# A change to a kernel

A Trainium2 kernel in raw Bass. Each change is traced through the code before it is run; then its result is given, and at the end why.

## The inputs

From the reference program:

~~~python
D_MODEL = 1024
BATCH = 1
SEQ = 256
DEPTH = 1
DEC_BATCH = 8
DEC_SEQ = 4
PAST_LEN = 2048
PAGE_SIZE = 128
A_HEADS = 8
A_HEAD_DIM = 64
A_WIDTH = A_HEADS * A_HEAD_DIM
DILATED = ((128, 1), (512, 4), (2048, 16))
WIN_MAX = max(w for w, _ in DILATED)
QB = 128
POOL_WINDOWS = (2, 4, 8, 16)
POOL_GROUPS = len(POOL_WINDOWS)
B_WIDTH = D_MODEL - A_WIDTH
POOL_GROUP_DIM = B_WIDTH // POOL_GROUPS
POOL_STATE = max(POOL_WINDOWS) - 1
MIX_IN = 3 * A_WIDTH + B_WIDTH
MIX_OUT = A_WIDTH + B_WIDTH
N_MEM = 256
X_HEADS = 4
X_HEAD_DIM = D_MODEL // X_HEADS
X_WIDTH = X_HEADS * X_HEAD_DIM
N_EXPERTS = 32
TOP_K = 4
D_FF = D_MODEL
SWIGLU_LIMIT = 7.0
SWIGLU_ALPHA = 1.702
MOE_BLOCK = 128
N_BUCKETS = 32
REL_MAX_DIST = WIN_MAX
RMS_EPS = 1e-6
NEG = -1e30
kernel_name = 'hybrid_dilated_pool_moe_decode_step'
_drawn_inputs = setup_inputs
def setup_inputs(seed: int = 0) -> dict:
    key = jax.random.key(seed)
    ks = iter(jax.random.split(key, 32))
    def nrm(shape, scale=1.0):
        return jax.random.normal(next(ks), shape, jnp.float32) * scale
    def gain(shape):
        return 1.0 + nrm(shape, 0.05)
    lb = min(WIN_MAX, PAST_LEN)
    return {
        'x_prompt': nrm((BATCH, SEQ, D_MODEL)),
        'x_sample': nrm((DEC_BATCH, DEC_SEQ, D_MODEL)),
        'cache_k_win': nrm((DEPTH, DEC_BATCH, lb, A_HEADS, A_HEAD_DIM)),
        'cache_v_win': nrm((DEPTH, DEC_BATCH, lb, A_HEADS, A_HEAD_DIM)),
        'state_pool': nrm((DEPTH, DEC_BATCH, POOL_STATE, B_WIDTH)),
        'cache_mem_k': nrm((DEPTH, DEC_BATCH, N_MEM, X_HEADS, X_HEAD_DIM)),
        'cache_mem_v': nrm((DEPTH, DEC_BATCH, N_MEM, X_HEADS, X_HEAD_DIM)),
        'mem_prompt': nrm((BATCH, N_MEM, D_MODEL)),
        'rel_bias': nrm((N_BUCKETS, A_HEADS), 0.5),
        'g_mix': gain((DEPTH, D_MODEL)),
        'w_in': nrm((DEPTH, D_MODEL, MIX_IN), D_MODEL ** -0.5),
        'w_pool': nrm((DEPTH, POOL_GROUPS, POOL_GROUP_DIM, POOL_GROUP_DIM), POOL_GROUP_DIM ** -0.5),
        'pool_scale': gain((DEPTH, B_WIDTH)),
        'w_out': nrm((DEPTH, MIX_OUT, D_MODEL), MIX_OUT ** -0.5),
        'g_mem': gain((DEPTH, D_MODEL)),
        'g_x': gain((DEPTH, D_MODEL)),
        'w_xq': nrm((DEPTH, D_MODEL, X_WIDTH), D_MODEL ** -0.5),
        'w_xk': nrm((DEPTH, D_MODEL, X_WIDTH), D_MODEL ** -0.5),
        'w_xv': nrm((DEPTH, D_MODEL, X_WIDTH), D_MODEL ** -0.5),
        'w_xo': nrm((DEPTH, X_WIDTH, D_MODEL), X_WIDTH ** -0.5),
        'g_ff': gain((DEPTH, D_MODEL)),
        'w_router': nrm((DEPTH, D_MODEL, N_EXPERTS), D_MODEL ** -0.5),
        'b_router': nrm((DEPTH, N_EXPERTS), 0.01),
        'w_gate_up': nrm((DEPTH, N_EXPERTS, D_MODEL, 2 * D_FF), D_MODEL ** -0.5),
        'b_gate_up': nrm((DEPTH, N_EXPERTS, 2 * D_FF), 0.01),
        'w_down': nrm((DEPTH, N_EXPERTS, D_FF, D_MODEL), D_FF ** -0.5),
        'b_down': nrm((DEPTH, N_EXPERTS, D_MODEL), 0.01),
        'g_final': gain((D_MODEL,)),
    }
def setup_inputs(seed=0):
    import zlib
    import numpy as np
    out = dict(_drawn_inputs(seed))
    spreads = {}
    factors = {'g_x': 3.142, 'b_gate_up': 8.0, 'b_down': 8.0}
    for name, (base, spread) in spreads.items():
        noise = np.random.default_rng([zlib.crc32(name.encode()), seed]).standard_normal(out[name].shape)
        drawn = base * np.exp(spread * noise) if base else spread * noise
        out[name] = __import__('jax').numpy.asarray(drawn.astype(out[name].dtype))
    for name, factor in factors.items():
        out[name] = (out[name] * factor).astype(out[name].dtype)
    return out
~~~

## The kernel

This version passes the check below. Parts that the changes do not touch are left out, as marked.

~~~python
import math
from contextlib import ExitStack
import concourse.bass as bass
import numpy as np
from concourse import mybir
P = 128
D = 1024
KC = D // P
SEQ, DEC_B, DEC_T = 256, 8, 4
NS = DEC_B * DEC_T
T = SEQ + NS
TOK = [(0, P), (P, P), (SEQ, NS)]
PAST = 2048
HEADS, HD = 8, 64
AW = HEADS * HD
# ... lines 16 to 25 left out
NEG = -1e30
EPS = 1e-6
BUCKETS = 32
TOEP = 384
# ... lines 30 to 41 left out
def constants():
    dist = 255 - np.arange(TOEP)
    count = (dist <= 128).astype(int) + (dist % 4 == 0) + (dist % 16 == 0)
    ok = (dist >= 0) & (count > 0)
    toep = bias_rows(dist, np.where(ok, np.log(np.maximum(count, 1)), NEG))
# ... lines 47 to 55 left out
    qb, qt = np.arange(NS)[None, :] // DEC_T, np.arange(NS)[None, :] % DEC_T
    fresh_mask = np.where((kb == qb) & (kt <= qt), np.where(kt == qt, math.log(3.0), 0.0), NEG)
# ... lines 58 to 67 left out
    return {
        "c_diag": diag,
        "c_xdiag": xdiag,
        "c_bias": np.concatenate([toep] + window + fresh, 1).astype(np.float32),
        "c_fresh": fresh_mask.astype(np.float32),
        "c_first": np.tile(first.reshape(1, 64), (P, 1)).astype(np.float32),
        "c_ident": np.eye(P, dtype=np.float32),
# ... lines 75 to 79 left out
def build(nc, i, o):
# ... lines 81 to 84 left out
    with ctx:
        def sb(name, shape, dt=f32):
            return ctx.enter_context(nc.sbuf_tensor(name, shape, dt))
        def sem(name):
            return ctx.enter_context(nc.semaphore(name))
        toep_dram = nc.dram_tensor("toep_dram", (HEADS, TOEP), f32, kind="Internal").ap()
# ... lines 91 to 100 left out
        ident = sb("ident", [P, P])
# ... lines 102 to 136 left out
        cb = mkTf[0:33, 0:TOEP + 10 * P]
        rb = mkTf[0:33, 1300:1308]
# ... lines 139 to 141 left out
        before = mkTf[:, 256:384]
# ... lines 143 to 148 left out
        toep_sb = att[0:HEADS, 8000:8000 + TOEP]
# ... lines 150 to 152 left out
        bsw = sb("bsw", [P, 3, DEC_T, HEADS])
        bfr = sb("bfr", [NS, DEC_B, DEC_T, HEADS])
        pp = sb("pp", [P, 4, DEC_T, HEADS])
        pr = sb("pr", [P, 4, DEC_T, HEADS])
# ... lines 157 to 211 left out
        bank = [ctx.enter_context(nc.psum_tensor(f"bank{b}", [P, 512], f32)) for b in range(8)]
        sx_bank = bank[7]
        jobs = []
        def add(*name):
            jobs.append(name)
        for t in range(3):
            for h in range(2):
                add("tr1", t, h)
        add("toep")
        for c in range(4):
            add("u", c)
        for c in range(3):
            add("qkv", 0, c)
        add("state"), add("qkv", 2)
        add("utp"), add("uts"), add("trq", 2), add("trk", 2), add("fresh", 0), add("fresh", 1), add("trq", 0), add("trk", 0)
        for c in range(3):
            add("qkv", 1, c)
# ... lines 229 to 235 stand in the diff
        FILL = {(b, lot): [] for b in range(DEC_B) for lot in range(2)}
        for t in range(2):
            for h in range(2):
                FILL[0, t].append(("trm", t, h))
        for n, (t, h) in enumerate([(0, 0), (0, 1), (1, 0), (1, 1)]):
            FILL[1 + n // 2, n % 2].append(("mk", t, h))
            FILL[3, n // 2].append(("trmk", t, h))
            FILL[3 + n, 1].append(("mv", t, h))
        for lot in range(2):
            for f in FILL[0, lot]:
                add(*f)
# ... lines 247 to 255 stand in the diff
                add(*f)
            add("qb", b, 3), add("o", b - 1), add("s", b, 0), add("s", b, 1)
# ... lines 258 to 265 stand in the diff
        add("pvt", DEC_B - 2), add("o", DEC_B - 1), add("out", 0, 0), add("out", 0, 1), add("pv", DEC_B - 1)
        add("out", 1, 0), add("out", 1, 1), add("pvt", DEC_B - 1), add("out", 2)
        for b in range(2):
            for m in range(2):
                add("trck", b, m, 0), add("trck", b, m, 1)
        for t in range(3):
            add("tr2", t, 0), add("tr2", t, 1)
        for c in range(8):
            add("xq", c)
        XUNITS = [(hp, qt) for hp in range(2) for qt in range(2)]
        CROSS = [("keys", 2), ("scores", 1), ("xs", 0), ("keys", 3), ("scores", 2), ("xs", 1), ("xpt", 0), ("keys", 4), ("scores", 3),
                 ("xo_", 0), ("keys", 5), ("scores", 4), ("xs", 2), ("xpt", 1), ("keys", 6), ("scores", 5), ("xo_", 1), ("keys", 7),
                 ("scores", 6), ("xs", 3), ("scores", 7), ("xpt", 2), ("xo_", 2)]
        for kind, n in CROSS:
            if kind == "keys":
                for m in range(2):
                    add("trck", n, m, 0), add("trck", n, m, 1)
            elif kind != "scores":
                add(kind, n)
        add("xpts"), add("xpt", 3), add("xo_", 3)
        for g in range(2):
            for h in range(2):
                add("pvx", g, h)
        for g in range(2):
# ... lines 290 to 296 stand in the diff
        bank_free = [sem(f"bank_free{b}") for b in range(TURN)]
        def place(name):
            n = number[name]
            return n % TURN, n // TURN
        def take(pe, *name):
            b, use = place(name)
            if use:
                pe.wait_ge(bank_free[b], use)
            return bank[b], bank_full[b]
        def product(eng, *name):
            b, use = place(name)
            eng.wait_ge(bank_full[b], use + 1)
            return bank[b], bank_free[b]
        def read_out(eng, *name):
            b, use = place(name)
            eng.wait_ge(bank_free[b], use + 1)
        loaded = {}
        def load(eng, name, out, in_):
            eng.dma_start(out, in_).then_inc(loaded[name], 16)
        for n in ("x0", "x1", "x2", "rel", "cbias", "cfresh", "cfirst", "ident", "before", "iota", "gcol", "wr",
                  "state", "wpool", "pscale", "toep", "mem", "expert", "diag", "xdiag", "braw0", "braw1", "braw2", "brow", "bdn",
# ... lines 318 to 328 left out
        late_k, late_v = sem("late_k"), sem("late_v")
# ... lines 330 to 365 left out
        most_in = sem("most_in")
        stored = {n: sem(f"stored_{n}") for n in ("copies", "kv", "pool", "mk", "mv", "y")}
        dve_done = sem("dve_done")
        act_done = sem("act_done")
        pool_done = sem("pool_done")
        onehot_in, pick_in, xe_in, xg_full, gc_in, uc_in, gu_in, sg_in, a_in, at_full, at_in, y_read = (
            sem(n) for n in ("onehot_in", "pick_in", "xe_in", "xg_full", "gc_in", "uc_in", "gu_in", "sg_in", "a_in", "at_full",
                             "at_in", "y_read"))
        gated_in, back_full, back_in, z_full, z_read = (sem(n) for n in ("gated_in", "back_full", "back_in", "z_full", "z_read"))
        xsum = sem("xsum")
        tall = sem("tall")
        hparts_in = sem("hparts_in")
        scale_in = sem("scale_in")
        rows_in = sem("rows_in")
        early_sum = sem("early_sum")
        early_root = sem("early_root")
        bf_in = sem("bf_in")
        left_in = sem("left_in")
        gt_full, gt_in = sem("gt_full"), sem("gt_in")
        fin = sem("fin")
        bank_g, bank_u, bank_t, bank_b, bank_y = bank[0:5]
        bank_z, bank_x = bank[5:7], bank[7]
        ROUTED = (0, 2, 1)
        BACK = [(0, 0), (2, None), (0, 1), (1, 0), (1, 1)]
        LAST = (2, 0, 1)
        KEEP = PAST - DEC_T
        pieces = []
        for b in range(DEC_B):
            for src, dst in (("cache_k_win", "k_win_sample"), ("cache_v_win", "v_win_sample")):
                for h in range(2):
                    pieces.append(tuple(ap.rearrange("s h d -> (s h d)").rearrange("(c j a n) -> c a j n", c=2, a=16, j=8)[h]
                                        for ap in (o[dst][0, b, 0:KEEP], i[src][0, b, DEC_T:PAST])))
        w_in = i["w_in"][0].rearrange("(k p) n -> k p n", p=P)
        def wch(name):
            return i[name][0].rearrange("(k p) n -> k p n", p=P)
# ... lines 401 to 411 stand in the diff
            load(sp, "gcol", gcol[:, :, :], i["g_all"])
            load(sp, "rel", rb[0:BUCKETS, :], i["rel_bias"])
            load(sp, "cbias", cb[:, 0:TOEP + 6 * P + 4 * NS], i["c_bias"])
            for k in range(KC):
                sp.dma_start(wide[:, k, :], w_in[k]).then_inc(wide_in[k], 16)
            load(sp, "cfresh", fmask[:, :], i["c_fresh"])
            load(sp, "state", state, i["state_pool"][0].rearrange("b s d -> (b s) d"))
            load(sp, "cfirst", bs, i["c_first"])
            load(sp, "wpool", wpool, i["w_pool"][0].rearrange("g c e -> c g e"))
            load(sp, "pscale", pscale[:, :], i["pool_scale_col"])
            load(sp, "iota", iota[:, :], i["c_iota"])
            def copy(n):
                for _ in range(n):
                    dst, src = pieces.pop(0)
                    sp.dma_start(dst, src).then_inc(stored["copies"], 16)
# ... lines 427 to 429 left out
            def slim_round(r):
# ... lines 431 to 434 left out
                for n, k in enumerate(LEAVES if r == 3 else range(KC)):
# ... lines 436 to 453 left out
            load(sp, "mem", hn[:, 0:2, :], i["mem_prompt"][0].rearrange("(p t) d -> p t d", p=P))
            load(sp, "diag", own, i["c_diag"])
            load(sp, "anti", anti, i["c_anti"])
            copy(COPIES.pop(0))
            sp.wait_ge(toep_out, 16)
            sp.wait_ge(squares, 5)
            skew = bass.AP(toep_dram.tensor, 0, [[1, P], [TOEP, HEADS], [1, SEQ]])
            load(sp, "toep", bias, skew)
            slim_first(range(6))
            copy(COPIES.pop(0))
            sp.wait_ge(w_read, 3)
            window(kwin[1], i["cache_k_win"], 1, k_in[1])
            sp.wait_ge(w_read, 5)
            window(kwin[0], i["cache_k_win"], 2, k_in[0])
            sp.wait_ge(w_read, 7)
            window(vwin, i["cache_v_win"], 0, v_in)
            sp.wait_ge(scored, 1)
            slim_first(range(6, KC))
            copy(COPIES.pop(0))
            for b in range(1, DEC_B):
                if 1 < b < DEC_B - 1:
                    sp.wait_ge(scored, b)
# ... lines 476 to 486 stand in the diff
                sp.dma_start(dst, i[name][0, b].rearrange("(p m) h d -> p m (h d)", p=P)).then_inc(s, 16)
            for b in range(4):
                cache_mem(cmem[b], "cache_mem_k", b, ck_in[b])
            copy(COPIES.pop(0))
            slim_round(3)
            bb, use = place(("pvt", DEC_B - 1))
            sp.wait_ge(bank_full[bb], use + 1)
            for b in range(4):
                cache_mem(cmem[4 + b], "cache_mem_v", b, cv_in[b])
            for s in range(3):
                load(sp, f"braw{s}", braw[32 * s:32 * s + 32, :], i["b_gate_up"][0])
            bb, use = place(("tr2", 1, 1))
            sp.wait_ge(bank_full[bb], use + 1)
            load(sp, "xdiag", xown, i["c_xdiag"])
            for b in range(4, DEC_B):
# ... lines 502 to 504 left out
                if b == 5:
                    copy(COPIES.pop(0))
# ... lines 507 to 511 left out
            copy(COPIES.pop(0))
            b, use = place(("xo_", 3))
            sp.wait_ge(bank_full[b], use + 1)
            load(sp, "before", before, i["c_before"])
            load(sp, "wr", wr, i["w_router"][0].rearrange("(p k) n -> p k n", k=KC))
            copy(COPIES.pop(0))
            b, use = place(("pvxt", 1))
            sp.wait_ge(bank_full[b], use + 1)
            load(sp, "bdn", bdn, i["b_down"][0])
            load(sp, "brow", brow, bass.AP(i["b_router"].tensor, 0, [[0, P], [1, EXPERTS]]))
            load(sp, "expert", expert1, i["c_expert"])
            sp.wait_ge(stored["mv"], 16)
            load(sp, "gfin", gfin, i["g_final_rows"])
# ... lines 525 to 530 left out
            def step0():
# ... lines 532 to 534 left out
                copy(COPIES.pop(0))
# ... lines 536 to 546 left out
            copy(len(pieces))
# ... lines 548 to 555 left out
            for c, t in enumerate(LAST):
# ... lines 557 to 563 left out
        def _(pool):
# ... lines 565 to 576 left out
            read_out(pool, "toep")
# ... lines 578 to 636 left out
                    pool.wait_ge(bf_in, 2 * part + h + 1)
                    src = hn[:, 1, c] if part == 0 else rest[:, c]
                    nc.gpsimd.tensor_tensor(rest[:, c], src, hparts[1][:, part, c], ALU.subtract).then_inc(left_in, 1)
            pool.wait_ge(left_in, 4)
            pool.wait_ge(stored["kv"], 64)
            pool.wait_ge(stored["pool"], 48)
            pool.wait_ge(stored["mk"], 16)
            pool.wait_ge(stored["mv"], 16)
        @block.scalar
        def _(act):
            A = nc.scalar.activation
            step = [0]
            def link(ins):
                step[0] += 1
                ins.then_inc(act_done, 1)
                act.wait_ge(act_done, step[0])
# ... lines 653 to 660 stand in the diff
                n = TOK[t][1]
                act.wait_ge(loaded[f"x{t}"], 16)
                root(t, n, x[0:n, t, :], hn[0:n, t, :])
            def rows_out(t):
                for c in range(3):
                    ps, s = product(act, "qkv", t, c)
                    A(qkvn[:, c, t, :], ps[:, :], ACT.Copy, scale=stat[:, 28 + t:29 + t] if c == 0 else stat[:, t:t + 1]).then_inc(s, 1)
            ps, s = product(act, "toep")
            A(toep_sb, ps[0:HEADS, 0:TOEP], ACT.Copy).then_inc(s, 1)
            act.wait_ge(loaded["mem"], 16)
            for t in range(2):
                root(3 + t, P, hn[:, t, :], att[:, 9024:10048])
            act.wait_ge(rooted, 1)
            rows_out(0)
            ps, s = product(act, "state")
# ... lines 676 to 680 left out
            def late_keys(b):
                act.wait_ge(k_in[b % 2], 64 * (b // 2 + 1))
                if b:
                    late_rows(kwin[b % 2][:, 8, :], kwin[b % 2], late_k)
                else:
                    late_rows(late_first, near_first, late_k)
            def late_values(b):
                act.wait_ge(v_in, 64 * (b + 1))
                late_rows(vwin[:, 8, :], vwin, late_v)
# ... lines 690 to 717 left out
            def unit_pt(u):
                w = 2 * P * (UNITS[u][1] + 1)
                ps, s = product(act, "pt", u)
# ... lines 721 to 725 left out
            def fill(name):
                kind, t, h = name
                ps, s = product(act, *name)
                if kind == "trm":
# ... lines 730 to 733 left out
                elif kind == "mk":
                    A(hn[:, t, 512 * h:512 * h + 512], ps[:, :], ACT.Copy, scale=stat[:, 3 + t:4 + t]).then_inc(s, 1)
                elif kind == "trmk":
# ... lines 737 to 777 left out
            for t, (t0, n) in enumerate(TOK):
# ... lines 779 to 807 left out
            for kind, n in CROSS:
                if kind == "keys":
                    act.wait_ge(xs_part, n - 1)
                    keys_in(n)
                elif kind == "xs":
                    prompt_exp(n)
                elif kind == "xpt":
# ... lines 815 to 818 left out
                elif kind == "xo_":
# ... lines 820 to 833 left out
            read_out(act, "xo", 0, 0), read_out(act, "xo", 0, 1)
            root(16, P, x[:, 0, :], hn[:, 0, :])
            read_out(act, "xo", 2)
# ... lines 837 to 845 left out
            read_out(act, "xo", 1, 1)
            A(hn[:, 1, 512:D], x[:, 1, 512:D], ACT.Square, accum_out=meansq[:, 17:18]).then_inc(early_sum, 1)
            read_out(act, "xo", 1, 0)
# ... lines 849 to 862 left out
            for t, (t0, n) in enumerate(TOK):
# ... lines 864 to 890 left out
            for c, t in enumerate(LAST):
# ... lines 892 to 895 left out
        def _(dve):
# ... lines 897 to 902 left out
            def inverse_root(col, n, count):
                dve.wait_ge(squares, count)
# ... lines 905 to 911 left out
            def norm(col, n, src, dst, count):
                inverse_root(col, n, count)
# ... lines 914 to 924 left out
            V.memset(rb[32:33, :], 1.0).then_inc(rb_rep, 1)
# ... lines 926 to 928 left out
            for t in range(2):
# ... lines 930 to 933 left out
                ins = V.tensor_scalar(rdiag[:, t, :], ident[:, :], stat[:, t:t + 1], None, ALU.mult)
# ... lines 935 to 937 left out
            V.tensor_copy(bsw[:, 0:2, :, :], sx_bank[:, 256:272].rearrange("p (k h) -> p k h", h=HEADS).unsqueeze(2).broadcast_to([P, 2, DEC_T, HEADS]))
            V.tensor_copy(bsw[:, 2, :, :], sx_bank[:, 272:304].rearrange("p (t h) -> p t h", h=HEADS))
            dve.wait_ge(loaded["cfresh"], 16)
            for b in range(DEC_B):
                ins = V.tensor_tensor(bfr[:, b, :, :], sx_bank[0:NS, 304:336].rearrange("p (t h) -> p t h", h=HEADS),
                                      fmask[:, 4 * b:4 * b + 4].unsqueeze(2).broadcast_to([NS, DEC_T, HEADS]), ALU.add)
# ... lines 944 to 954 left out
            for g, w in enumerate(POOLW):
# ... lines 956 to 971 left out
            for c in range(3):
                V.tensor_copy(rowsel[NS * c:NS * c + NS, :], ident[NS * c:NS * c + NS, NS * c:NS * c + NS])
# ... lines 974 to 980 left out
            def logits(u):
                hp, qt = UNITS[u]
                nk = P * (qt + 1)
                if u >= 2:
                    b_, use = place(("pt", u - 2))
# ... lines 986 to 1009 left out
            def shares(b):
                dve.wait_ge(zall, b + 1)
                link(V.reciprocal(zz, zz))
                V.tensor_tensor(pr[:, :, :, :].rearrange("p k t h -> p k (t h)"), pr[:, :, :, :].rearrange("p k t h -> p k (t h)"),
                                zz.unsqueeze(1).broadcast_to([P, 4, 32]), ALU.mult).then_inc(prob, 1)
            def keep(b):
                if b:
                    b_, use = place(("pvt", b - 1))
                    dve.wait_ge(bank_full[b_], use + 1)
                else:
                    dve.wait_ge(loaded["diag"], 16)
                ps, s = product(dve, "pv", b)
                V.tensor_tensor(kept, ps[:, :], own[:, 0:AW], ALU.mult).then_inc(s, 1)
            def row(b, t):
                kw, pd = kwin[b % 2], prod if b else prod_first
                ps, s = product(dve, "qb", b, t)
# ... lines 1026 to 1039 stand in the diff
            def largest_score(b):
                s = S_[b % 2]
                link(V.tensor_tensor(s, s, bsw[:, :, :, :], ALU.add))
                link(V.tensor_reduce(mx, s.rearrange("p k t h -> p (t h) k"), AX.X, ALU.max))
                V.tensor_tensor(mx[0:NS, :], mx[0:NS, :], bfr[:, b, :, :].rearrange("p t h -> p (t h)"), ALU.max).then_inc(scored, 1)
            for h in range(2):
                ps, s = product(dve, "fresh", h)
                dst = bfr[:, :, :, :].rearrange("p b t (c h) -> p h c (b t)", h=2)[:, h]
                V.tensor_tensor(dst, dst, ps[0:NS, 0:128].rearrange("p (c q) -> p c q", q=NS), ALU.add).then_inc(s, 1)
            for t in range(2):
# ... lines 1050 to 1055 stand in the diff
                read_out(dve, "fresh", h)
            largest_score(0)
# ... lines 1058 to 1063 stand in the diff
                if b > 1:
# ... lines 1065 to 1070 stand in the diff
                        dve.wait_ge(expd, 2)
                        share(0, 1, P)
                    if t < 3:
                        (shift, sums, shares)[t](b - 1)
                    if b >= 2 and t == 0:
                        keep(b - 2)
                    if t == 2:
                        logits(b)
                largest_score(b)
            dve.wait_ge(expd, 2 * DEC_B)
            share(DEC_B - 1, DEC_B, P * (UNITS[DEC_B - 1][1] + 1))
            shift(DEC_B - 1), keep(DEC_B - 2), sums(DEC_B - 1), shares(DEC_B - 1)
            for u in range(2):
                b_, use = place(("s", DEC_B - 1, u))
                dve.wait_ge(bank_full[b_], use + 1)
            link(V.memset(qm, 0.0))
# ... lines 1087 to 1103 left out
            for t, (t0, n) in enumerate(TOK):
# ... lines 1105 to 1130 left out
            for kind, n in CROSS:
                if kind == "keys":
                    dve.wait_ge(xs_part, n - 1)
                    keys_in(n)
                elif kind == "xs":
                    xmax(n)
                elif kind == "xpt" and n < 2:
# ... lines 1138 to 1151 left out
            def largest(t):
                n = TOK[t][1]
                ps, s = product(dve, "route", t)
                V.scalar_tensor_tensor(out=logit[0:n, t, :], in0=ps[0:n, 0:EXPERTS], scalar=stat[0:n, 16 + t:17 + t], in1=brow[0:n, :],
                                       op0=ALU.mult, op1=ALU.add).then_inc(s, 1)
                read_out(dve, "route", t)
# ... lines 1158 to 1163 left out
            def slots(t):
                n = TOK[t][1]
                ps, s = product(dve, "pos", t)
                V.tensor_copy(posn[0:n, t, :], ps[0:n, 0:EXPERTS]).then_inc(s, 1)
                read_out(dve, "pos", t)
# ... lines 1169 to 1173 left out
            def scale_of(t, n, count):
                inverse_root(16 + t, n, count)
                dve.sem_inc(scale_in, 1)
            def gained_half(h):
                for kh in range(2):
                    ps, s = product(dve, "tr3", 1, h, kh)
# ... lines 1180 to 1191 left out
            residual("xo", 0)
            scale_of(0, P, 9)
            residual("xo", 2)
            gained("tr3", tb, gff, (0,))
            scale_of(2, NS, 10)
            residual("xo", 1, (1,))
# ... lines 1198 to 1201 left out
            gained("tr3", tb, gff, (2,))
            largest(2)
            gained_half(1)
            residual("xo", 1, (0,))
# ... lines 1206 to 1224 left out
            ps, s = product(dve, "count")
# ... lines 1226 to 1239 left out
            for t, (t0, n) in enumerate(TOK):
                link(V.tensor_scalar(stat[0:n, 20 + t:21 + t], top[0:n, t, 0:1], -1.0, None, ALU.mult))
            dve.sem_inc(toph, 1)
            for t, n in enumerate(MROWS):
# ... lines 1244 to 1248 left out
            for t, (t0, n) in enumerate(TOK):
# ... lines 1250 to 1271 left out
            def step_(n, e, i, pair):
                if i % 2:
                    for t, (t0, m) in enumerate(TOK):
# ... lines 1275 to 1311 left out
            for c, t in enumerate(LAST):
# ... lines 1313 to 1317 left out
        def _(pe):
            M = nc.tensor.matmul
            TR = nc.tensor.transpose
            def transposes(name, count, tiles=(0, 1, 2)):
                for t in tiles:
                    t0, n = TOK[t]
                    pe.wait_ge(normed, count + t)
                    for h in range(2):
                        ps, s = take(pe, name, t, h)
                        for c in range(4):
                            ins = TR(ps[:, P * c:P * c + n], hn[0:n, t, 512 * h + P * c:512 * h + P * c + P], ident[0:n, 0:n])
                        ins.then_inc(s, 1)
            pe.wait_ge(loaded["ident"], 16)
            for t, (t0, n) in enumerate(TOK):
                if t < 2:
                    pe.wait_ge(loaded[f"x{t}"], 16)
                else:
                    pe.wait_ge(normed, 1)
                for h in range(2):
                    ps, s = take(pe, "tr1", t, h)
                    for c in range(4):
                        cols = slice(512 * h + P * c, 512 * h + P * c + P)
                        ins = TR(ps[:, P * c:P * c + n], x[0:n, t, cols] if t < 2 else hn[0:n, t, cols], ident[0:n, 0:n])
                    ins.then_inc(s, 1)
# ... lines 1342 to 1355 stand in the diff
            tk = [take(pe, "qkv", 0, c) for c in range(3)]
            for k in range(KC):
                pe.wait_ge(wide_in[k], 16)
                for c in range(4):
                    ins = M(tu[c][0][:, 0:T], wide[:, k, 1536 + P * c:1536 + P * c + P], ta[:, k, :], start=k == 0, stop=k == KC - 1)
                    if k == KC - 1:
                        ins.then_inc(tu[c][1], 1)
                for c in range(3):
                    ins = M(tk[c][0][:, :], ta[:, k, 0:P], wide[:, k, 512 * c:512 * c + 512], start=k == 0, stop=k == KC - 1)
                    if k == KC - 1:
                        ins.then_inc(tk[c][1], 1)
                if k == 0:
                    pe.wait_ge(rdiag_in, 1)
                    for t in range(2):
                        ins = M(sx_bank[:, P * t:P * t + P], ones[:, :], rdiag[:, t, :], start=True, stop=True)
# ... lines 1371 to 1374 left out
            for c in range(4):
                ins = TR(ps[:, ns * c:ns * c + ns], state[:, P * c:P * c + P], ident[0:ns, 0:ns])
# ... lines 1377 to 1385 left out
            for c in range(4):
                ins = TR(ps[0:STATE, P * c:P * c + P], uP[:, c, UP - STATE:UP], ident[:, :])
            ins.then_inc(s, 1)
            ps, s = take(pe, "uts")
            for c in range(4):
                ins = TR(ps[0:NS, P * c:P * c + P], unew[:, c, :], ident[:, :])
            ins.then_inc(s, 1)
            def turn_rows(t):
                t0, n = TOK[t]
                for ci, name, src in ((0, "trq", qn), (1, "trk", kn)):
                    read_out(pe, *(("qkv", t, ci) if t < 2 else ("qkv", 2)))
                    ps, s = take(pe, name, t)
                    for c in range(4):
                        if name == "trq" and t < 2:
                            ins = M(ps[:, P * c:P * c + n], src[0:n, t, P * c:P * c + P], anti, start=True, stop=True)
                        else:
                            ins = TR(ps[:, P * c:P * c + n], src[0:n, t, P * c:P * c + P], ident[0:n, 0:n])
# ... lines 1403 to 1412 left out
            def row(b, t):
                ps, s = take(pe, "qb", b, t)
                r = DEC_T * b + t
                M(ps[:, :], rowsel[:, r:r + 1].broadcast_to([96, P]), qparts, start=True, stop=True).then_inc(s, 1)
            ROWS_AT = {0: (0, 1), 2: (2,), 3: (3,)}
            tk = [take(pe, "qkv", 1, c) for c in range(3)]
            for k in range(KC):
# ... lines 1420 to 1425 left out
                for t in ROWS_AT.get(k, ()):
                    pe.wait_ge(qparts_in, 1)
                    row(0, t)
            row(1, 0), row(1, 1)
# ... lines 1430 to 1440 left out
            def turned(u):
                hp, qt = UNITS[u]
                pe.wait_ge(scaled, u + 1)
                ps, s = take(pe, "pt", u)
# ... lines 1445 to 1449 left out
            def unit_values(u):
                hp, qt = UNITS[u]
                read_out(pe, "pt", u)
# ... lines 1453 to 1484 left out
            def fill(name):
                kind, t, h = name
                if kind == "trm":
                    ps, s = take(pe, *name)
                    for c in range(4):
                        ins = TR(ps[:, P * c:P * c + P], hn[:, t, 512 * h + P * c:512 * h + P * c + P], ident[:, :])
                    ins.then_inc(s, 1)
                elif kind in ("mk", "mv"):
                    if h == 0:
                        read_out(pe, "trm", t, 0), read_out(pe, "trm", t, 1)
                    ps, s = take(pe, *name)
                    for k in range(KC):
                        if t == 0 and h == 0:
                            pe.wait_ge(slim_in[k], 16 if kind == "mk" else 32)
                        ins = M(ps[:, :], ta[:, k, P * t:P * t + P], slim[:, k, 512 * h:512 * h + 512], start=k == 0, stop=k == KC - 1)
                    ins.then_inc(s, 1)
                else:
                    read_out(pe, "mk", t, h)
                    ps, s = take(pe, *name)
                    for c in range(4):
                        ins = TR(ps[:, P * c:P * c + P], hn[:, t, 512 * h + P * c:512 * h + P * c + P], ident[:, :])
                    ins.then_inc(s, 1)
# ... lines 1507 to 1517 stand in the diff
                            ins = M(ps[g, :], flat[0:NS, 3, :], vn[0:NS, 2, :], start=False, stop=True, tile_position=(0, 32 * t))
                        else:
                            ins = M(ps[g, :], flat[:, kind, :], vwin[:, 8 if kind == 2 else 4 * kind + t, :], start=k == 0, stop=False)
                ins.then_inc(s, 1)
            def turn_values(b):
                read_out(pe, "pv", b)
                ps, s = take(pe, "pvt", b)
                for c in range(4):
                    ins = M(ps[:, 4 * c:4 * c + 4], kept[:, P * c:P * c + P], own[:, AW:AW + DEC_T], start=True, stop=True)
                ins.then_inc(s, 1)
            for lot in range(2):
                for f in FILL[0, lot]:
                    fill(f)
            pe.wait_ge(loaded["wpool"], 16)
            for g in range(4):
                pe.wait_ge(pooled, g + 1)
# ... lines 1534 to 1541 stand in the diff
                for f in FILL[b, 0]:
                    fill(f)
                row(b, 3)
                unit_values(b - 1)
                scores(b)
# ... lines 1547 to 1554 stand in the diff
            turn_values(DEC_B - 2)
            unit_values(DEC_B - 1)
            round_[0] = 3
            read_out(pe, "o", DEC_B - 1)
            rows_times("out", 0, tb, P, 0)
            values(DEC_B - 1)
            rows_times("out", 1, tb, P, P)
            turn_values(DEC_B - 1)
            read_out(pe, "pvt", DEC_B - 1)
            rows_times("out", 2, tb, NS, SEQ)
            def turn_keys(b):
                pe.wait_ge(ck_in[b % 4], 16 * (b // 4 + 1))
                for m in range(2):
                    for h in range(2):
                        ps, s = take(pe, "trck", b, m, h)
                        for c in range(4):
                            ins = TR(ps[:, P * c:P * c + P], cmem[b % 4][:, m, 512 * h + P * c:512 * h + P * c + P], ident[:, :])
# ... lines 1572 to 1600 left out
            def xturned(u):
                pe.wait_ge(scaled, 9 + u)
                ps, s = take(pe, "xpt", u)
                for h in range(2):
                    for c in range(2):
                        z = P * (2 * h + c)
                        ins = TR(ps[:, z:z + P], lg[u % 2][:, h, P * c:P * c + P], ident[:, :])
# ... lines 1608 to 1621 left out
            for kind, n in CROSS:
                if kind == "keys":
                    turn_keys(n)
                elif kind == "scores":
                    cross_scores(n)
                elif kind == "xs":
                    xscores(n)
                elif kind == "xpt":
# ... lines 1630 to 1634 left out
            for m in range(2):
                ins = TR(ps[:, P * m:P * m + P], px[:, P * m:P * m + P], ident[:, :])
# ... lines 1637 to 1665 left out
            def turned_rows(t):
                t0, n = TOK[t]
                src = x[0:n, t, :].rearrange("n (p k) -> n k p", k=KC)
                for h in range(2):
                    ps, s = take(pe, "tr3", t, h)
                    for c in range(4):
                        ins = TR(ps[:, P * c:P * c + n], src[:, 4 * h + c, :], ident[0:n, 0:n])
                    ins.then_inc(s, 1)
            def turned_half(h):
                src = x[:, 1, :].rearrange("n (p k) -> n k p", k=KC)
                for kh in range(2):
                    ps, s = take(pe, "tr3", 1, h, kh)
                    for c in range(4):
                        rows = src[:, 4 * kh + c, 64 * h:64 * h + 64]
                        out = ps[64 * h:64 * h + 64, P * c:P * c + P]
                        ins = M(out, rows, ident[:, :], start=True, stop=True) if h else TR(out, rows, ident[:, :])
                    ins.then_inc(s, 1)
            def route(t):
                t0, n = TOK[t]
                read_out(pe, "tr3", t, 0), read_out(pe, "tr3", t, 1)
                ps, s = take(pe, "route", t)
                for k in range(KC):
                    ins = M(ps[0:n, 0:EXPERTS], tb[:, k, t0:t0 + n], wr[:, k, :], start=k == 0, stop=k == KC - 1)
                ins.then_inc(s, 1)
            def route_half(h):
                read_out(pe, "tr3", 1, h, 0), read_out(pe, "tr3", 1, h, 1)
                for k in range(KC):
                    ins = M(route1[0][:, 0:EXPERTS], tb[64 * h:64 * h + 64, k, P:2 * P], wr[64 * h:64 * h + 64, k, :],
                            start=h == 1 and k == 0, stop=h == 0 and k == KC - 1)
                if h == 0:
                    ins.then_inc(route1[1], 1)
            def half_times(h, ks):
                tk = tile1[h]
                for k in ks:
                    ins = M(tk[0][:, :], ta[:, k, P:2 * P], slim[:, k, 512 * h:512 * h + 512], start=k == 0, stop=k == KC - 1)
                    if k == KC - 1:
                        ins.then_inc(tk[1], 1)
                    elif h == 0:
                        ins.then_inc(slim_used, 1)
            def position(t):
                n = TOK[t][1]
                at = ROUTED.index(t)
                pe.wait_ge(hots, at + 1)
                ps, s = take(pe, "pos", t)
                for t_ in ROUTED[:at]:
                    m = TOK[t_][1]
                    M(ps[0:n, 0:EXPERTS], ones[0:m, 0:n], msk[0:m, t_, :], start=t_ == 0, stop=False)
                M(ps[0:n, 0:EXPERTS], before[0:n, 0:n], msk[0:n, t, :], start=at == 0, stop=True).then_inc(s, 1)
            rows_times("xo", 0, ta, P, 0)
            rows_times("xo", 2, ta, NS, SEQ)
            read_out(pe, "xo", 0, 0), read_out(pe, "xo", 0, 1)
            turned_rows(0)
            tile1 = {1: take(pe, "xo", 1, 1)}
            half_times(1, range(KC))
            pe.wait_ge(loaded["wr"], 16)
            route(0)
            read_out(pe, "xo", 2)
            turned_rows(2)
            tile1[0] = take(pe, "xo", 1, 0)
            half_times(0, range(KC // 2))
            route(2)
            read_out(pe, "xo", 1, 1)
            turned_half(1)
            pe.wait_ge(loaded["before"], 16)
            position(0)
            half_times(0, range(KC // 2, KC))
# ... lines 1732 to 1742 stand in the diff
            for t, (t0, n) in enumerate(TOK):
                ins = M(ps[0:1, 0:EXPERTS], ones[0:n, 0:1], msk[0:n, t, :], start=t == 0, stop=t == 2)
            ins.then_inc(s, 1)
            def gather(n, half, bk=bank_x):
                for k in range(4 * half, 4 * half + 4):
                    c = 2 * CAP * (k % 4)
                    for t in range(2):
                        for s in range(3):
                            M(bk[:, c:c + 2 * CAP], hparts[t][:, s, P * k:P * k + P], onehot[:, t, :], start=t == 0 and s == 0, stop=False)
                    ins = M(bk[:, c:c + 2 * CAP], hparts2[:, P * k:P * k + P], onehot[0:96, 2, :], start=False, stop=True)
                ins.then_inc(xg_full, 1)
            pe.wait_ge(hparts_in, 1)
            pe.wait_ge(onehot_in, 2)
            pe.wait_ge(bf_in, 5)
            gather(0, 0)
# ... lines 1758 to 1781 left out
            def step_(n, i, pair, first=False):
                buf = 1 - i // 2
                pe.wait_ge(pick_in, n + 1)
                for q, bk in enumerate((bank_g, bank_u)):
# ... lines 1786 to 1790 left out
                for k in range(KC):
# ... lines 1792 to 1795 left out
                    for q, bk in enumerate((bank_g, bank_u)):
# ... lines 1797 to 1800 left out
                    if k == 1 and i == 0 and first:
                        pe.wait_ge(gmats, 3)
                        for t, (t0, m) in enumerate(TOK):
                            ins = TR(bank_b[0:EXPERTS, t0:t0 + m], gmat[0:m, t, :], ident[0:m, 0:m])
# ... lines 1805 to 1807 left out
                if i % 2:
                    pe.wait_ge(gated_in, pair + 1)
                    for t, (t0, m) in enumerate(TOK):
                        ins = TR(bank_b[:, t0:t0 + m], gated[0:m, t, :], ident[0:m, 0:m])
# ... lines 1812 to 1817 left out
                for j in range(4):
                    ins = TR(bank_t[:, P * j:P * j + P], act_[:, P * j:P * j + P], ident[:, :])
# ... lines 1820 to 1846 left out
_OUTS = [
    ("y_prompt", (1, SEQ, D)), ("y_sample", (DEC_B, DEC_T, D)),
    ("k_win_prompt", (1, 1, SEQ, HEADS, HD)), ("v_win_prompt", (1, 1, SEQ, HEADS, HD)),
    ("pool_prompt", (1, 1, STATE, AW)),
    ("mem_k_prompt", (1, 1, NMEM, XH, XHD)), ("mem_v_prompt", (1, 1, NMEM, XH, XHD)),
    ("k_win_sample", (1, DEC_B, PAST, HEADS, HD)), ("v_win_sample", (1, DEC_B, PAST, HEADS, HD)),
    ("pool_sample", (1, DEC_B, STATE, AW)),
]
_PLAIN = ["x_prompt", "x_sample", "cache_k_win", "cache_v_win", "state_pool", "cache_mem_k", "cache_mem_v",
          "mem_prompt", "rel_bias", "w_in", "w_pool", "w_out", "w_xq", "w_xk", "w_xv", "w_xo", "w_router",
          "b_router", "w_gate_up", "b_gate_up", "w_down", "b_down"]
def kernel(**inputs):
# ... lines 1859 to 1869 left out
    ins = {n: nc.dram_tensor(f"in_{n}", a.shape, _mybir.dt.from_np(a.dtype), kind="ExternalInput").ap() for n, a in arrays.items()}
    outs = {n: nc.dram_tensor(f"out_{n}", shape, _mybir.dt.float32, kind="ExternalOutput").ap() for n, shape in _OUTS}
# ... lines 1872 to 1874 left out
~~~

## The check

Each version is built for the chip and then run in the instruction-level simulator with its race detector on. The run must end, and the outputs must be finite and agree with the reference within bounds. A version can fail by a data race, a semaphore race, a deadlock, NaN or inf, wrong values, a read of memory that it has not written, or a refusal by the build. The simulator fills memory that was never written with NaN and refuses most reads of bytes that still belong to an earlier tile.

## Change 1, to the kernel above

~~~diff
--- before.py
+++ after.py
@@ -229,7 +229,7 @@
         for t in range(DEC_T):
             add("qb", 0, t)
         add("qb", 1, 0), add("qb", 1, 1), add("trq", 1), add("trk", 1)
-        COPIES = [4, 1, 3, 1, 2, 2, 2, 2, 2, 2, 3, 2, 2, 2]
+        COPIES = [5, 1, 3, 1, 2, 2, 2, 2, 2, 2, 3, 2, 1, 3]
         ROUND_AT = {3: 1, 7: 2}
         UNITS = [(hp, qt) for hp in range(4) for qt in range(2)]
         add("s", 0, 0), add("s", 0, 1)
@@ -247,9 +247,7 @@
         for g in range(4):
             add("pool", g)
         for b in range(1, DEC_B):
-            if b == 1:
-                add("qb", b, 2)
-            add("pt", b - 1)
+            add("qb", b, 2), add("pt", b - 1)
             if b >= 2:
                 add("pvt", b - 2)
             for f in FILL[b, 0]:
@@ -258,8 +256,6 @@
             if b + 1 < DEC_B:
                 add("qb", b + 1, 0), add("qb", b + 1, 1)
             add("pv", b - 1)
-            if b + 1 < DEC_B:
-                add("qb", b + 1, 2)
             for f in FILL[b, 1]:
                 add(*f)
         add("pt", DEC_B - 1)
@@ -290,7 +286,7 @@
             add("pvxt", g)
         add("xo", 0, 0), add("xo", 0, 1), add("xo", 2), add("tr3", 0, 0), add("tr3", 0, 1), add("xo", 1, 1), add("route", 0)
         add("tr3", 2, 0), add("tr3", 2, 1), add("xo", 1, 0), add("route", 2), add("tr3", 1, 1, 0), add("tr3", 1, 1, 1), add("pos", 0)
-        add("route", 1), add("pos", 2), add("tr3", 1, 0, 0), add("tr3", 1, 0, 1), add("pos", 1), add("count")
+        add("tr3", 1, 0, 0), add("tr3", 1, 0, 1), add("route", 1), add("pos", 2), add("pos", 1), add("count")
         number = {name: n for n, name in enumerate(jobs)}
         assert len(number) == len(jobs)
         bank_full = [sem(f"bank_full{b}") for b in range(TURN)]
@@ -401,11 +397,11 @@
         SLIM = ["w_xk", "w_xv", "w_out", "w_xq", "w_xo"]
         LEAVES = [0, 4, 1, 5, 2, 6, 3, 7]
         SLIM_LAST = [("mk", 1, 1), ("mv", 1, 1), ("out", 2), ("xq", 7), None]
-        ident_rows, second_rows = i["c_ident"], i["x_prompt"][0, P:2 * P, :]
         block = ctx.enter_context(nc.Block())
         @block.sync
         def _(sp):
-            for t in (0, 2):
+            load(sp, "ident", ident[:, :], i["c_ident"])
+            for t in (0, 2, 1):
                 t0, n = TOK[t]
                 src = i["x_prompt"][0, t0:t0 + n, :] if t < 2 else i["x_sample"].rearrange("b t d -> (b t) d")
                 load(sp, f"x{t}", x[0:n, t, :], src)
@@ -476,11 +472,11 @@
                     window(kwin[(b + 1) % 2], i["cache_k_win"], b + 1, k_in[(b + 1) % 2])
                 if b in ROUND_AT:
                     slim_round(ROUND_AT[b])
+                else:
+                    copy(COPIES.pop(0))
                 bb, use = place(("pv", b - 1))
                 sp.wait_ge(bank_full[bb], use + 1)
                 window(vwin, i["cache_v_win"], b, v_in)
-                if b not in ROUND_AT:
-                    copy(COPIES.pop(0))
             copy(COPIES.pop(0))
             sp.wait_ge(scored, DEC_B)
             def cache_mem(dst, name, b, s):
@@ -653,8 +649,6 @@
             def root(col, n, src, junk, wait_eps=False):
                 link(A(junk, src, ACT.Square, accum_out=meansq[0:n, col:col + 1]))
                 A(stat[0:n, col:col + 1], meansq[0:n, col:col + 1], ACT.Sqrt, bias=eps[0:n, :], scale=1.0 / D).then_inc(squares, 1)
-            load(act, "ident", ident[:, :], ident_rows)
-            load(act, "x1", x[:, 1, :], second_rows)
             act.wait_ge(consts, 2)
             link(A(stat[:, 35:36], eps[:, :], ACT.Sqrt))
             for t in (2, 0, 1):
@@ -1026,14 +1020,10 @@
                 if b:
                     pair = kw[:, 0:8, :].rearrange("p (k s) n -> p k s n", k=2)[:, :, t, :]
                     V.tensor_tensor(pd[:, 0:2, :], pair, ps[:, :].unsqueeze(1).broadcast_to([P, 2, AW]), ALU.mult)
-                    if t == 0:
-                        dve.wait_ge(late_k, b + 1)
                     V.tensor_tensor(pd[:, 2, :], kw[:, 8, :], ps[:, :], ALU.mult).then_inc(s, 1)
                 else:
                     V.tensor_tensor(pd[:, 0, :], near_first[:, t, :], ps[:, :], ALU.mult)
                     V.tensor_tensor(pd[:, 1, :], far_first[:, t, :], ps[:, :], ALU.mult)
-                    if t == 0:
-                        dve.wait_ge(late_k, 1)
                     V.tensor_tensor(pd[:, 2, :], late_first, ps[:, :], ALU.mult).then_inc(s, 1)
                 read_out(dve, "qb", b, t)
                 link(V.tensor_reduce(S_[b % 2][:, :, t, :], pd.rearrange("p k (h d) -> p k h d", d=HD), AX.X, ALU.add))
@@ -1050,6 +1040,7 @@
                 inverse_root(3 + t, P, 4 + t)
             dve.sem_inc(rooted, 1)
             dve.wait_ge(k_in[0], 64)
+            dve.wait_ge(late_k, 1)
             for t in range(DEC_T):
                 row(0, t)
             for h in range(2):
@@ -1058,6 +1049,7 @@
             dve.wait_ge(loaded["toep"], 16)
             dve.wait_ge(stored["pool"], 48)
             dve.wait_ge(k_in[1], 64)
+            dve.wait_ge(late_k, 2)
             row(1, 0), shift(0)
             logits(0)
             for b in range(1, DEC_B):
@@ -1065,6 +1057,7 @@
                     dve.wait_ge(expd, 2 * b)
                     share(b - 1, b, P * (UNITS[b - 1][1] + 1))
                 dve.wait_ge(k_in[b % 2], 64 * (b // 2 + 1))
+                dve.wait_ge(late_k, b + 1)
                 for t in range(0 if b > 1 else 1, DEC_T):
                     row(b, t)
                     if b == 1 and t == 1:
@@ -1342,14 +1335,14 @@
             pe.wait_ge(loaded["cbias"], 16)
             pe.wait_ge(loaded["rel"], 16)
             pe.wait_ge(rb_rep, 1)
-            ps, s = take(pe, "toep")
-            M(ps[0:HEADS, 0:TOEP], rb, cb[:, 0:TOEP], start=True, stop=True).then_inc(s, 1)
             for kind in range(6):
                 c = TOEP + P * kind
                 M(sx_bank[:, 256 + 8 * kind:264 + 8 * kind], cb[:, c:c + P], rb, start=True, stop=True)
             for t in range(DEC_T):
                 c = TOEP + 6 * P + NS * t
                 M(sx_bank[0:NS, 304 + 8 * t:312 + 8 * t], cb[:, c:c + NS], rb, start=True, stop=True)
+            ps, s = take(pe, "toep")
+            M(ps[0:HEADS, 0:TOEP], rb, cb[:, 0:TOEP], start=True, stop=True).then_inc(s, 1)
             for t in range(3):
                 read_out(pe, "tr1", t, 0), read_out(pe, "tr1", t, 1)
             tu = [take(pe, "u", c) for c in range(4)]
@@ -1507,11 +1500,10 @@
             def values(b):
                 pe.wait_ge(prob, b + 1)
                 pe.wait_ge(v_in, 64 * (b + 1))
+                pe.wait_ge(late_v, b + 1)
                 ps, s = take(pe, "pv", b)
                 flat = pr[:, :, :, :].rearrange("p k t h -> p k (t h)")
-                for k, kind in enumerate((0, 1, 2, 3)):
-                    if kind == 2:
-                        pe.wait_ge(late_v, b + 1)
+                for k, kind in enumerate((2, 0, 1, 3)):
                     for t in range(DEC_T):
                         g = slice(32 * t, 32 * t + 32)
                         if kind == 3:
@@ -1534,8 +1526,7 @@
                 ps, s = take(pe, "pool", g)
                 M(ps[:, 0:T], wpool[:, g, :], dT[:, g, :], start=True, stop=True).then_inc(s, 1)
             for b in range(1, DEC_B):
-                if b == 1:
-                    row(b, 2)
+                row(b, 2)
                 turned(b - 1)
                 if b >= 2:
                     turn_values(b - 2)
@@ -1547,8 +1538,6 @@
                 if b + 1 < DEC_B:
                     row(b + 1, 0), row(b + 1, 1)
                 values(b - 1)
-                if b + 1 < DEC_B:
-                    row(b + 1, 2)
                 for f in FILL[b, 1]:
                     fill(f)
             turned(DEC_B - 1)
@@ -1732,11 +1721,11 @@
             b_, use = place(("xo", 1, 0))
             pe.wait_ge(bank_full[b_], use + 1)
             pe.sem_inc(slim_used, 1)
+            read_out(pe, "xo", 1, 0)
+            turned_half(0)
             route1 = take(pe, "route", 1)
             route_half(1)
             position(2)
-            read_out(pe, "xo", 1, 0)
-            turned_half(0)
             route_half(0)
             position(1)
             ps, s = take(pe, "count")
~~~

### Trace

1. The hunks, in order.
- `COPIES` values change: feeds `copy`, `pieces`, `stored["copies"]`.
- Job list: `("qb", b, 2)` goes back to the head of trip b for every b; bank numbering.
- Job list: the early `("qb", b + 1, 2)` is removed.
- Job list tail: `tr3,1,0,*` moves ahead of `route,1` and `pos,2`.
- SP loads `ident` first and `x1` after `x0`, `x2`; names `ident_rows`, `second_rows` go.
- SP: `copy` moves ahead of the `pv` wait and the `vwin` window.
- ACT: the two loads go.
- DVE `row`: the `late_k` waits go, and return ahead of the `row` calls in three hunks.
- PE: the `toep` matmul moves behind the ten `sx_bank` matmuls.
- PE `values`: `late_v` wait hoisted, order `(2, 0, 1, 3)`.
- PE loop: `row(b, 2)` follows the job list (two hunks).
- PE tail: `read_out(pe, "xo", 1, 0)` and `turned_half(0)` move ahead of `take(pe, "route", 1)`.

2. `COPIES`. There are 8·2·2 = 32 pieces. The old sum is 4+1+3+1+2·6+3+2+2+2 = 30. The new sum is 5+1+3+1+12+3+2+1+3 = 31. Can `pieces.pop(0)` run dry? The list still has 14 entries, 31 ≤ 32, and `copy(len(pieces))` takes the last one. The total on `stored["copies"]` stays 512. Printed pops number 3 + 5 + 1 + 1 + 1 + 1 + 1 + 1 = 14, matching the list. Each piece reads an input and writes its own part of rows `0:KEEP`, so earlier issue creates no conflict. The hunk that moves `copy` within the b loop still pops for b = 1, 2, 4, 5, 6.

3. Loads. The SP loop's `src` for t = 1 is `x_prompt[0, 128:256]`, the former `second_rows`, onto `loaded["x1"]`. Each semaphore still gets one DMA of 16. PE waits `loaded["ident"]` and `loaded[f"x{t}"]`; ACT waits `loaded[f"x{t}"]`. No semaphore wait sat in the removed ACT lines, and both removed names lose their only printed uses.

4. `toep`. Do the DVE reads of `sx_bank[:, 256:336]` stay ordered? They follow `rdiag_in`-gated matmuls into the same bank; the DVE wait itself is in lines 935 to 937, left out. Whether it is on those later matmuls or on `toep`, it now covers all ten writes: the Trainium skill, "PSUM — Partial Sum Buffer", states that matmuls start and complete in program order. Job 6 is `toep`; `take(pe, "u", c)` ×4 and `qkv` ×3 are held together, so `TURN` is at least 7, and `sx_bank = bank[7]` stands outside, giving 7. Job 6 has use 0 and no wait. The move only adds order.

5. `late_k`. ACT's `late_keys(b)` waits `k_in[b % 2]`, then signals `late_k`. DVE now waits for 1 before `row(0, 0)`, 2 before `row(1, 0)`, and b+1 before trip b. These equal the old values, and every read of `kw[:, 8, :]` or `late_first` comes after them. Can the earlier wait close a cycle? The wait moves up only past `product(dve, "qb", b, 0)` and at most two multiplies that increment nothing. Between the hoisted wait and the old one DVE signals no one, so ACT cannot depend on the skipped span. The b = 1 wait in the loop repeats 2 and is already met.

6. `values`. `late_v` moves ahead of `take` and of matmuls without increments, so no cycle arises. With order (2, 0, 1, 3), k = 0 is kind 2: four matmuls with `start=True` on partitions 32t..32t+32, then kinds 0 and 1 add, then kind 3 with `start=False, stop=True`. Does one start clear another group? The same skill page says groups in different quadrants of one bank are independent. Every group is opened by kind 2 and the sum has the same four terms.

7. The `qb` rotation. PE trip b issues `qb b,2`, `pt b-1`, `pvt b-2`, fills, `qb b,3`, `o`, `s`, `s`, `qb b+1,0`, `qb b+1,1`, `pv b-1`, fills; the job list reads the same. Does a take wait on a job whose reader needs later PE work? Counting seven back from `qb b,2`, with n fills in lot 1 of trip b−1: n = 1 (after trips 1, 2, 4, 5, 6) gives fill, `pv`, `qb b,1`, `qb b,0`, `s1`, `s0`, `o b-2`; n = 3 (after trip 3) gives `s 3,1`. The job `o b-2` is read out after its own matmuls, and `s b-1` is read by `logits(b - 1)` at t = 2 of DVE trip b−1, which waits only on `pt b-3`. Both come earlier on every engine. For `pt b-1` and later jobs the set of predecessors is unchanged up to the swap of `qb b,2` with the fills. The first fill of lot 1 now reaches back to `qb b,3` instead of `o b-1`; DVE frees it in `row(b, 3)` after `shares(b - 1)`, already needed by `values(b - 1)`. DVE's `row(b, 2)` follows `shift` and `sums` of b−1 and now waits on PE passing the lot-1 fills of trip b−1; those need `slim_in`, whose SP waits are left out, and `slim_round(1)` at b = 3 follows `scored ≥ 3`, from DVE trip 2, ahead of `mv 0,0` in trip 3. No cycle appears in the printed lines.

8. The tail. New order, numbered from `xo 0,0` = 0: 9 `xo 1,0`, 10 `route 2`, 11 and 12 `tr3 1,1,*`, 13 `pos 0`, 14 and 15 `tr3 1,0,*`, 16 `route 1`, 17 `pos 2`, 18 `pos 1`, 19 `count`. Seven back: 14→7 and 15→8 (`tr3 2,*`, read out in `route(2)`), 16→9 (`xo 1,0`, already awaited by `read_out(pe, "xo", 1, 0)`), 17→10, 18→11, 19→12. All are free before the take. No group stays open across a reuse: `route1` holds job 16, next user would be 23.

9. Does DVE serve PE's new order? PE now blocks at `read_out(pe, "xo", 1, 0)` before `position(2)`. DVE runs `largest(2)`, `gained_half(1)`, `residual("xo", 1, (0,))`. These need `route 2`, `tr3 1,1,*` and `xo 1,0`, all issued before the block. If `slots(0)` precedes, `position(0)` is also earlier. After it, `slots(2)`, `gained_half(0)`, `largest(1)` lie in lines 1206 to 1224, left out. Either order of the first two is served: `turned_half(0)` waits only on banks 7 and 8 of the numbering, `route_half(1)` on `tr3 1,1,*`, `position(2)` on `hots ≥ 2`, set after `largest(2)`. Only `route_half(0)` needs `gained_half(0)`, as before. `turned_half(0)` reads `x[:, 1, 0:512]` still directly behind the wait that covers the residual write.

10. Weighing. No step reached a failure. Job order and take order agree in steps 7 and 8, the accumulation flags hold in step 6, and the counts hold in step 2. The riskiest new access is the rotated take of `qb b,2` and the `tr3 1,0,*` banks; `pe.wait_ge(bank_free[b], use)` in `take` closes both, and `read_out(pe, "xo", 1, 0)` closes the read of `x`. A deadlock through left-out waits remains the residual risk. The forecast is a pass.

Verdict before the run: it passes the check (chance of passing: 88 in 100).

### Result

The version failed with a data race.

~~~text
PsumBankConflict: PSUM bank conflict (core 0): PE WRITE(bank5) and the earlier PE WRITE(bank5) both use PSUM bank 5, partitions 0-31, and nothing orders them: the earlier instruction is PE instruction #1088 and engine PE is only synchronized with PE instructions through #1080. PSUM collision: two Tensor Engine matmuls from different row tiles (stationary operands at SBUF partitions 64 and 0, tiling mode 64x128) write the same PSUM bank quadrant (partitions 0-127 and 0-127) without ordering. The PE array runs different row tiles of one tiling mode concurrently; on trn2 this is NRT error 1004 (PSUM_COLLISION) at 4 or more fp32 columns per matmul and silently wrong sums at 1-2 columns.
Prior Instruction I-4722 :  PE Matmult out=[dt.float32@bank5_set:[[512, 128], [1, 32]]] in=[dt.float32@mkT_set+131296:[[2048, 64], [1, 32]], dt.float32@tb_set+149600:[[2304, 64], [1, 128]]] start_tensor_calc=False stop_tensor_calc=False tile_size=(64, 128) tile_position=(64, 0) 
Current Instruction I-4729 :  PE Matmult wait:S[bank_free4]>=31 out=[dt.float32@bank5_set:[[512, 128], [1, 32]]] in=[dt.float32@mkT_set:[[2048, 64], [1, 32]], dt.float32@tb_set+128:[[2304, 64], [1, 128]]] start_tensor_calc=False stop_tensor_calc=False tile_size=(64, 128) tile_position=(0, 0) 
~~~

## Trying a fix

I-4722 is the k = 7 matmul of `route_half(1)`, on operand rows 64 up. I-4729 is the k = 0 matmul of `route_half(0)`, on rows 0 up. Both write bank 5 from different row tiles, where queue order is not enough. Before the change, `turned_half(0)` stood between them. The `read_out` of `tr3 1,0` then brought back a completion issued after `route_half(1)`. Moving it ahead leaves that `read_out` (`bank_free4 >= 31`) covering PE only through #1080, eight matmuls before #1088. A repair must make PE wait for a completion later than #1088. The moved order can stay, because `position(2)` lies between and signals `bank_full`. Waiting there needs no DVE step, whereas `read_out` of `pos 2` would rest on left-out DVE lines. No other printed accumulation switches between 64-row tiles.

~~~diff
--- before.py
+++ after.py
@@ -1727,4 +1727,6 @@
             route_half(1)
             position(2)
+            b_, use = place(("pos", 2))
+            pe.wait_ge(bank_full[b_], use + 1)
             route_half(0)
             position(1)
~~~

Matmuls complete in program order, so the last increment of `position(2)` puts all of `route_half(1)` behind the new wait. The count `use + 1` is reached only by `pos 2`, whose matmuls are already issued, so the wait cannot close a cycle. Job 17's bank gets no further job before `count`, so no later increment disturbs it. The same form already stands above for `xo 1,0`. The remaining risk is a later fault that this one hid. Chance of passing: 89 in 100.

The patched version passed the check.

The run confirms that a completion wait between the halves removes the conflict; the patched version was not run on a chip. The patch cures the fault. It asks slightly more than needed, because `route_half(0)` now also waits for `position(2)`. The repair did not have to wait for a completion later than #1088: an increment on #1088 itself, the last matmul of `route_half(1)`, and a wait for it would do. All of change 1 stays. Putting `route_half(1)` back ahead of `turned_half(0)` would also restore order, but gives up that move. No hunk was tested alone.

## Why change 1 failed

The rule is in the Trainium skill, "PSUM — Partial Sum Buffer": different row tiles may not use one bank at the same time, and software must order them. The page reports error 1004 at 4 or more fp32 columns, and 32 are written here; whether a chip would be exposed is not shown.

The trace in hindsight. Step 9 went wrong at "Only `route_half(0)` needs `gained_half(0)`, as before." The dependency itself is true, but the step tested the tail for deadlock and did not ask what else that wait ordered. The printed `route_half` shows two partition halves, `tb[64 * h:64 * h + 64, k, P:2 * P]`, accumulating into one `route1[0]`, and for h = 1 no `then_inc` at all.

Step 8's "No group stays open across a reuse" looked at bank reuse, not at the two writers inside job 16. Step 4 cited the PSUM page for program order, which serves the `toep` move, but the trace did not apply that page's rule on row tiles to the tail. Step 10 therefore named the wrong riskiest access: the missing order was between two writes of PE itself.

One slip in step 9: "banks 7 and 8 of the numbering" are jobs 7 and 8. Step 2's counts (32 pieces, sums 30 and 31, 14 pops) hold.

To carry over. When a change touches two runs of matmuls that write one PSUM bank quadrant from different row tiles of one tiling mode (operands starting at different partitions), or the work and waits between them, check that a semaphore wait or an explicit drain of PE ahead of the second run still covers completion of the first. This holds within one accumulation group too. A wait that remains in place may now refer only to work issued before the first run.
